# A change to a kernel

A Trainium2 kernel in Tile. Each change is traced through the code before it is run; then its result is given, and at the end why.

## The inputs

From the reference program:

~~~python
D_MODEL = 1024
BATCH = 1
SEQ = 1024
DEPTH = 2
HEAD_DIM = 64
N_HEADS = 4
GROUP_W = N_HEADS * HEAD_DIM
N_GROUPS = 4
D_MIX = N_GROUPS * GROUP_W
ROPE_THETA = 10000.0
ATT_BLOCK = 128
NEG = -1e30
LN_EPS = 1e-5
A_KV_HEADS = 2
A_WINDOW = 128
B_CONV = 4
B_CHUNK = 128
B_FBIAS_LO = 3.0
B_FBIAS_HI = 6.0
C_CHUNK = 64
C_EPS = 1e-6
CMP_LEN = 32
CMP_STRIDE = 16
SLC_LEN = 64
N_SEL = 8
NSA_WINDOW = 512
SLC_QBLOCK = 32
FORCE_SCORE = 1e6
DN_ALPHA = (2.0 * DEPTH) ** 0.25
DN_BETA = (8.0 * DEPTH) ** -0.25
SPLITS = (
    ('a_q', GROUP_W), ('a_k', A_KV_HEADS * HEAD_DIM), ('a_v', A_KV_HEADS * HEAD_DIM), ('a_z', GROUP_W),
    ('b_qk', 2 * GROUP_W), ('b_v', GROUP_W), ('b_if', 2 * N_HEADS), ('b_o', GROUP_W), ('b_z', GROUP_W),
    ('c_q', GROUP_W), ('c_f', GROUP_W), ('c_i', GROUP_W), ('c_z', GROUP_W),
    ('d_q', GROUP_W), ('d_kv', 6 * HEAD_DIM), ('d_g', 3 * N_HEADS), ('d_z', GROUP_W),
)
N_COLS = sum(size for _, size in SPLITS)
def setup_inputs(seed: int = 0) -> dict:
    key = jax.random.key(seed)
    ks = jax.random.split(key, 17)
    f32 = jnp.float32
    nrm = lambda k, shape, s: s * jax.random.normal(k, shape, f32)
    x = jax.random.normal(ks[0], (BATCH, SEQ, D_MODEL), f32)
    ln0_g = 1.0 + nrm(ks[1], (D_MODEL,), 0.02)
    ln0_b = nrm(ks[2], (D_MODEL,), 0.02)
    w_in = nrm(ks[3], (DEPTH, D_MODEL, N_COLS), D_MODEL ** -0.5)
    off_f = _col_offset('b_if') + N_HEADS
    b_in = nrm(ks[4], (DEPTH, N_COLS), 0.02)
    b_in = b_in.at[:, off_f:off_f + N_HEADS].add(jnp.linspace(B_FBIAS_LO, B_FBIAS_HI, N_HEADS, dtype=f32))
    a_sinks = nrm(ks[5], (DEPTH, N_HEADS), 0.5)
    b_conv_w = nrm(ks[6], (DEPTH, B_CONV, 2 * GROUP_W), B_CONV ** -0.5)
    b_conv_b = nrm(ks[7], (DEPTH, 2 * GROUP_W), 0.02)
    c_lb = nrm(ks[8], (DEPTH, GROUP_W), 0.5)
    c_norm_g = 1.0 + nrm(ks[9], (DEPTH, GROUP_W), 0.02)
    d_cmp_pe = nrm(ks[10], (DEPTH, 2, CMP_LEN, HEAD_DIM), 0.02)
    d_cmp_w1 = nrm(ks[11], (DEPTH, 2, CMP_LEN * HEAD_DIM, HEAD_DIM), (CMP_LEN * HEAD_DIM) ** -0.5)
    d_cmp_w2 = nrm(ks[12], (DEPTH, 2, HEAD_DIM, HEAD_DIM), HEAD_DIM ** -0.5)
    w_out = nrm(ks[13], (DEPTH, D_MIX, D_MODEL), DN_BETA * D_MIX ** -0.5)
    ln_g = 1.0 + nrm(ks[14], (DEPTH, D_MODEL), 0.02)
    ln_b = nrm(ks[15], (DEPTH, D_MODEL), 0.02)
    return {'x': x, 'ln0_g': ln0_g, 'ln0_b': ln0_b, 'w_in': w_in, 'b_in': b_in, 'a_sinks': a_sinks,
            'b_conv_w': b_conv_w, 'b_conv_b': b_conv_b, 'c_lb': c_lb, 'c_norm_g': c_norm_g,
            'd_cmp_pe': d_cmp_pe, 'd_cmp_w1': d_cmp_w1, 'd_cmp_w2': d_cmp_w2, 'w_out': w_out,
            'ln_g': ln_g, 'ln_b': ln_b}
def setup_inputs(seed=0):
    import zlib
    import numpy as np
    out = dict(_drawn_inputs(seed))
    spreads = {}
    factors = {'a_sinks': 8.0,
     'b_conv_b': 8.0,
     'c_lb': 6.222,
     'c_norm_g': 8.0,
     'd_cmp_pe': 8.0,
     'd_cmp_w1': 3.998}
    for name, (base, spread) in spreads.items():
        noise = np.random.default_rng([zlib.crc32(name.encode()), seed]).standard_normal(out[name].shape)
        drawn = base * np.exp(spread * noise) if base else spread * noise
        out[name] = jnp.asarray(drawn.astype(out[name].dtype))
    for name, factor in factors.items():
        out[name] = (out[name] * factor).astype(out[name].dtype)
    return out
~~~

## The kernel

This version passes the check below. Parts that the changes do not touch are left out, as marked.

~~~python
import math
from contextlib import ExitStack
import numpy as np
import concourse.bass as bass
import concourse.tile as tile
from concourse import mybir
from concourse._compat import with_exitstack
F32 = mybir.dt.float32
F32R = mybir.dt.float32r
BF16 = mybir.dt.bfloat16
I8 = mybir.dt.int8
AF = mybir.ActivationFunctionType
OP = mybir.AluOpType
AX = mybir.AxisListType
PSUM = bass.MemoryType.PSUM
T, D, DEPTH = 1024, 1024, 2
NT = T // 128
TH = T // 2
NTH = NT // 2
WB, AB, PB, PTB, PER_TILE = 6, 2, 6, 3, 1
SCALE_ORDER, SCALE_ACT = (1, 0, 3, 2), (1, 3)
HD, NH = 64, 4
NEG = -1e30
LN_EPS = 1e-5
C_EPS = 1e-6
ALPHA = (2.0 * DEPTH) ** 0.25
BIG = 2.0 ** 63
ROPE_THETA = 10000.0
N_CMP = 63
LEVELS = [1, 2, 4, 8, 16, 32, 64]
OFF = {}
# ... lines 32 to 37 left out
N_COLS = _o
def _r(name, a=0, n=None):
    return list(range(OFF[name] + a, OFF[name] + a + n))
def _perm(base):
    return [base + 64 * (2 * g + r) + d for r in range(2) for g in range(2) for d in range(64)]
_kv = OFF['d_kv']
CHUNKS = {
# ... lines 45 to 61 left out
CH_OFF = {}
_o = 0
for _n, _c in CHUNKS.items():
    CH_OFF[_n] = _o
    _o += len(_c)
assert _o == N_COLS
COL_ORDER = [c for v in CHUNKS.values() for c in v]
FEAT = ['dx', 'dz', 'cz', 'cf', 'cq', 'az', 'bz', 'bo', 'bq', 'bk']
FB = {}
# ... lines 71 to 74 left out
N_FB = _o
Y_ROWS = _perm(0) + list(range(256, 768)) + _perm(768)
# ... lines 77 to 80 left out
    lo = np.where(q[None, :] <= q[:, None], 0.0, NEG)
# ... lines 82 to 89 left out
    def tab(pos):
        ang = pos.astype(np.float32)[..., None] * inv
        cs, sn = np.cos(ang).astype(np.float32), np.sin(ang).astype(np.float32)
        return cs, sn
# ... lines 94 to 99 left out
    keep = np.where(forced | (j > cur), 0.0, 1.0)
    add = np.where(j > cur, NEG, np.where(forced, 1e6, 0.0))
# ... lines 102 to 123 left out
def bc(ap, n, axis):
    dims = [list(x) for x in ap.ap]
    dims.insert(1 + axis, [0, n])
    return bass.AP(tensor=ap.tensor, offset=ap.offset, ap=dims)
def raw(ap, off, dims):
    return bass.AP(tensor=ap.tensor, offset=ap.offset + off, ap=[list(ap.ap[0])] + [list(d) for d in dims])
@with_exitstack
def tile_hybrid(ctx, tc, I, out, dbg=None, depth=DEPTH):
    nc = tc.nc
    V, S, G, PE, SY = nc.vector, nc.scalar, nc.gpsimd, nc.tensor, nc.sync
    def f(ap):
        return ap.bitcast(F32)
    const = ctx.enter_context(tc.tile_pool(name="const", bufs=1))
    fix = ctx.enter_context(tc.tile_pool(name="fix", bufs=1))
    wp = ctx.enter_context(tc.tile_pool(name="wp", bufs=2))
    sm = ctx.enter_context(tc.tile_pool(name="sm", bufs=1))
    mp = ctx.enter_context(tc.tile_pool(name="mp", bufs=1))
    pj = ctx.enter_context(tc.tile_pool(name="pj", bufs=2, space=PSUM))
    psS = ctx.enter_context(tc.tile_pool(name="psS", bufs=3, space=PSUM))
    psT = ctx.enter_context(tc.tile_pool(name="psT", bufs=2, space=PSUM))
    dram = ctx.enter_context(tc.tile_pool(name="dram", bufs=2, space=bass.MemoryType.DRAM))
    psO = ctx.enter_context(tc.tile_pool(name="psO", bufs=1, space=PSUM))
    def cload(name, shape, q=SY):
        t_ = const.tile(shape, F32, name=name + "_sb")
        q.dma_start(t_, I[name])
        return t_
    def row_bc(src):
        return bass.AP(tensor=src.tensor, offset=src.offset, ap=[[0, 128], [1, src.shape[-1]]])
    acc = fix.tile([128, NTH, D], F32, tag="acc", name="acc")
    SY.dma_start(acc[:, 0, :], I['x'][0:128, :])
    ident = cload('ident', [128, 128])
    S.preload_act_table_set("natural_log_exp_and_others")
    def norm(x_t, gb, spread=False, dst=None):
        st = sm.tile([128, 2, 6], F32, tag="st", name="st", bufs=2)
        for j in range(2):
            V.bn_stats(out=st[:, j, :], in_=x_t[:, j * 512:(j + 1) * 512])
        mv = sm.tile([128, 2], F32, tag="mv", name="mv", bufs=2)
        V.bn_aggr(out=mv, in_=st)
        ve = sm.tile([128, 4], F32, tag="ve", name="ve", bufs=2)
        V.tensor_scalar(ve[:, 0:1], mv[:, 1:2], LN_EPS, None, op0=OP.add)
        S.activation(out=ve[:, 1:2], in_=ve[:, 0:1], func=AF.Ln)
        S.activation(out=ve[:, 2:3], in_=ve[:, 1:2], func=AF.Exp, scale=-0.5)
        V.tensor_tensor(ve[:, 1:2], ve[:, 2:3], ve[:, 2:3], op=OP.mult)
        V.tensor_tensor(ve[:, 1:2], ve[:, 1:2], ve[:, 0:1], op=OP.mult)
        V.tensor_scalar(ve[:, 1:2], ve[:, 1:2], -0.5, 1.5, op0=OP.mult, op1=OP.add)
        V.tensor_tensor(ve[:, 3:4], ve[:, 1:2], ve[:, 2:3], op=OP.mult)
        if spread:
            V.scalar_tensor_tensor(ve[:, 0:1], mv[:, 0:1], -1.0, ve[:, 3:4], op0=OP.mult, op1=OP.mult)
            S.activation(out=x_t, in_=x_t, func=AF.Identity, scale=ve[:, 3:4], bias=ve[:, 0:1])
            V.tensor_tensor(x_t, x_t, gb[0], op=OP.mult)
            G.tensor_tensor(x_t, x_t, gb[1], op=OP.add)
            return
        for j in range(2 if dst is not None else 1):
            c_ = slice(j * 512, (j + 1) * 512) if dst is not None else slice(0, D)
            V.scalar_tensor_tensor(x_t[:, c_], x_t[:, c_], mv[:, 0:1], gb[0][:, c_], op0=OP.subtract, op1=OP.mult)
            V.scalar_tensor_tensor(x_t[:, c_], x_t[:, c_], ve[:, 3:4], gb[1][:, c_], op0=OP.mult, op1=OP.add)
            if dst is not None:
                (SY if j else S).dma_start(dst[:, c_], x_t[:, c_])
    def load_gb(g, b, tag=None):
        if tag is not None:
            gb2 = mp.tile([128, 2, D], F32, tag=tag, name="gb2")
            gb = [gb2[:, 0, :], gb2[:, 1, :]]
        else:
            gb = [mp.tile([128, D], F32, tag="P", name="gb", bufs=PB) for _ in range(2)]
        SY.dma_start(gb[0], row_bc(g))
        SY.dma_start(gb[1], row_bc(b))
        return gb
    gb0 = load_gb(I['ln0_g'], I['ln0_b'])
    for t in range(1, NTH):
        S.dma_start(acc[:, t, :], I['x'][t * 128:(t + 1) * 128, :])
    cos = cload('cos', [128, NT, 32], S)
    sin = cload('sin', [128, NT, 32], S)
    masks = const.tile([128, 3, 128], F32R, name="masks_r")
    cmask = const.tile([128, NT, 64], F32R, name="cmask_r")
    identr = const.tile([128, 128], F32R, name="ident_r")
    rowok = const.tile([128, 1], F32, name="rowok_sb")
    rope_e = const.tile([32, 2, 64], F32, name="rope_e_sb")
    impk = const.tile([128, NTH, 2, 16], F32, name="impk_sb")
    lvm = const.tile([128, 7, 64], I8, name="lvm_i8")
    sel = const.tile([128, 1024], F32R, name="sel_sb")
    rowsel = const.tile([128, 8], F32, name="rowsel_sb")
    ones = const.tile([128, 128], F32, name="ones")
    G.memset(ones, 1.0)
    c_eps = const.tile([128, 1], F32, name="c_eps")
    G.memset(c_eps, C_EPS)
    G.tensor_copy(identr, ident)
    def load_consts():
        for name, dst in (('masks', masks), ('cmask', cmask), ('lvm', lvm), ('sel', sel)):
            d2 = dst.rearrange("p a b -> p (a b)") if len(dst.shape) == 3 else dst
            n = d2.shape[1]
            m_ = mp.tile([128, 1024], F32, tag="P", name="m_", bufs=PB)
            SY.dma_start(m_[:, :n], I[name] if len(I[name].shape) == 2 else I[name].rearrange("p a b -> p (a b)"))
            G.tensor_copy(d2, m_[:, :n])
        for name, dst in (('rowok', rowok), ('rope_e', rope_e), ('impk', impk), ('rowsel', rowsel)):
            SY.dma_start(dst, I[name])
    hT = {}
    def to_feature(h_t, t):
        for j in range(2):
            ps = pj.tile([128, 512], F32, tag="pj", name="ps_t")
            for i in range(4):
                PE.transpose(ps[:, i * 128:(i + 1) * 128], h_t[:, (4 * j + i) * 128:(4 * j + i + 1) * 128], ident)
            hi = hT['hi'][:, 4 * j:4 * j + 4, t * 128:(t + 1) * 128]
            lo = hT['lo'][:, 4 * j:4 * j + 4, t * 128:(t + 1) * 128]
            p3 = ps.rearrange("p (a b) -> p a b", a=4)
            S.copy(out=hi, in_=p3)
            V.tensor_tensor(lo, p3, f(hi), op=OP.subtract)
    def load_piece(src, n, nk=2, w=None):
        if w is None:
            w = wp.tile([128, 2, 552], F32R, tag="W", name="w_split", bufs=WB)
        wr = wp.tile([128, 552], F32, tag="wraw", name="w_raw", bufs=2)
        hi, lo, raw_ = w[:, 0, :nk * n], w[:, 1, :nk * n], wr[:, :nk * n]
        SY.dma_start(raw_, src)
        S.copy(out=hi, in_=raw_)
        G.tensor_tensor(lo, raw_, f(hi), op=OP.subtract)
        if nk == 1:
            return hi, lo
        return hi.rearrange("p (k n) -> p k n", k=nk), lo.rearrange("p (k n) -> p k n", k=nk)
    def load_in(l, ch):
        n = len(CHUNKS[ch])
        o = 8 * CH_OFF[ch]
        return [load_piece(I['w_in'][l, :, o + 2 * q_ * n:o + 2 * (q_ + 1) * n], n) for q_ in range(4)]
    def proj_tok(l, ch, evac, before=None):
        n = len(CHUNKS[ch])
        W = load_in(l, ch)
        bias = wp.tile([128, 276], F32, tag="bias", name="bias", bufs=1)
        SY.dma_start(bias[:, :n], row_bc(I['b_row'][l, CH_OFF[ch]:CH_OFF[ch] + n]))
        for t in range(NTH):
            if before is not None:
                before(t)
            ps = pj.tile([128, 512], F32, tag="pj", name="ps_p")
            for k in range(8):
                a = hT['hi'][:, k, t * 128:(t + 1) * 128]
                b = hT['lo'][:, k, t * 128:(t + 1) * 128]
                hi, lo = W[k // 2][0][:, k % 2, :], W[k // 2][1][:, k % 2, :]
                PE.matmul(ps[:, :n], a, hi, start=(k == 0), stop=False)
                PE.matmul(ps[:, :n], a, lo, start=False, stop=False)
                PE.matmul(ps[:, :n], b, hi, start=False, stop=(k == 7))
            evac(t, ps[:, :n], bias)
    def proj_feat(l, ch, evac):
        n = len(CHUNKS[ch])
        W = load_in(l, ch)
        for m in range(n // 128):
            ps = pj.tile([128, 512], F32, tag="pj", name="ps_f")
            for k in range(8):
                a = W[k // 2][0][:, k % 2, m * 128:(m + 1) * 128]
                b = W[k // 2][1][:, k % 2, m * 128:(m + 1) * 128]
                x1 = hT['hi'][:, k, :]
                x2 = hT['lo'][:, k, :]
                PE.matmul(ps, a, x1, start=(k == 0), stop=False)
                PE.matmul(ps, a, x2, start=False, stop=False)
                PE.matmul(ps, b, x1, start=False, stop=(k == 7))
            evac(m, ps)
    def sigmoid_to(e, src, nb):
        S.activation(out=e, in_=src, func=AF.Exp, scale=-1.0, bias=nb)
        V.tensor_scalar(e, e, BIG, None, op0=OP.min)
        S.activation(out=e, in_=e, func=AF.Ln, bias=1.0)
        S.activation(out=e, in_=e, func=AF.Exp, scale=-1.0)
    def rope(dst, src, H, ctab, stab, P=128, twice=False):
        t1 = sm.tile([128, 4, 64], F32, tag="rp1", name="rp1")[:P, :H]
        t2 = sm.tile([128, 4, 64], F32, tag="rp2", name="rp2")[:P, :H]
        G.tensor_tensor(t1.rearrange("p h (z d) -> p (h z) d", z=2), src.rearrange("p h (z d) -> p (h z) d", z=2),
                        bc(ctab, 2 * H, 0), op=OP.mult)
        sb = bc(stab, H, 0)
        G.tensor_tensor(t2[:, :, 0:32], src[:, :, 32:64], sb, op=OP.mult)
        G.tensor_tensor(t2[:, :, 32:64], src[:, :, 0:32], sb, op=OP.mult)
        if twice:
            t1, t2 = bc(t1, 2, 1), bc(t2, 2, 1)
        G.tensor_tensor(dst[..., 0:32], t1[..., 0:32], t2[..., 0:32], op=OP.subtract)
        G.tensor_tensor(dst[..., 32:64], t1[..., 32:64], t2[..., 32:64], op=OP.add)
    def stack_k(src, dst, P, w, extra=None):
        H = src.shape[1]
        ps = psT.tile([64, 4, 128], F32, tag="T", name="ps_k")
        for h in range(H):
            PE.transpose(ps[:, h, :P], src[:, h, :], ident[:P, :P])
        S.copy(out=dst[0:64], in_=ps[:, :H, :w])
        if extra is not None:
            S.copy(out=extra, in_=ps[:, 0, :w])
        V.tensor_tensor(dst[64:128], ps[:, :H, :w], f(dst[0:64]), op=OP.subtract)
    def stack_q(q_t):
        ps = psT.tile([128, 512], F32, tag="T", name="ps_q")
        for h in range(NH):
            PE.transpose(ps[:, h * 128:(h + 1) * 128], q_t[:, 128 * h:128 * h + 128], ident)
        A1 = mp.tile([128, 4, 128], F32R, tag="A1", name="A1", bufs=AB)
        A2 = mp.tile([128, 4, 128], F32R, tag="A2", name="A2", bufs=AB)
        a1 = A1.rearrange("p a b -> p (a b)")
        S.activation(out=a1, in_=ps, func=AF.Copy, scale=HD ** -0.5)
        V.scalar_tensor_tensor(A2.rearrange("p a b -> p (a b)"), ps, HD ** -0.5, f(a1), op0=OP.mult, op1=OP.subtract)
        return A1, A2
    def scores(i, k0, A1, A2, kcols, Kblk, weigh, win, sink=None, A3=None):
        nk = i + 1 - k0
# ... lines 314 to 316 left out
        stt = sm.tile([128, 4, 2, 4], F32, tag="stt", name="stt", bufs=3)
        P = []
        for c, (a, b) in enumerate(cuts):
# ... lines 320 to 322 left out
            Pc = [mp.tile([128, 2, 512], F32, tag="P", name="P", bufs=PB) for _ in range(2)]
            P.append(Pc)
            for h0 in range(0, NH, hb):
                Sp = psS.tile([128, 512], F32, tag="S", name="S_ps")[:, :hb * n].rearrange("p (h k) -> p h k", h=hb)
# ... lines 327 to 351 left out
        nm, sums, scl, tmp = (stt[:, z, 0:len(cuts), :] for z in range(4))
# ... lines 353 to 376 left out
    def values(sc, Vt, O, first, last):
        k0, cuts, P = sc
        nk = cuts[-1][1] // 128
        for c, (a, b) in enumerate(cuts):
            for kb in range(a // 128, b // 128):
                ps = psT.tile([128, 4, 128], F32, tag="T", name="ps_pt")
                for h in range(NH):
                    PE.transpose(ps[:, h, :], P[c][h // 2][:, h % 2, kb * 128 - a:kb * 128 - a + 128], ident)
                PT = mp.tile([128, 4, 128], F32, tag="PT", name="PT", bufs=PTB)
# ... lines 386 to 393 left out
    lay, hd = {}, {}
    def groups(stage):
        l, hf = stage // 2, stage % 2
        T0 = NTH * hf
        if hf == 0:
            fb = sm.tile([128, 2, N_FB], F32, tag="fb", name="fb", bufs=2)
# ... lines 400 to 403 left out
        gi = sm.tile([128, NTH, 20], F32, tag="gi", name="gi")
        def pb(ch, m):
            j = FB[ch] + m
            return fb[:, 0, j:j + 1], fb[:, 1, j:j + 1]
        def new_y():
            return mp.tile([128, 2, 2, TH], F32R, tag="Y", name="Y")
        def y_split(Y, t, yf):
            y3 = yf.rearrange("p (a b) -> p a b", a=2)
            hi = Y[:, 0, :, t * 128:(t + 1) * 128]
            S.copy(out=hi, in_=y3)
            G.tensor_tensor(Y[:, 1, :, t * 128:(t + 1) * 128], y3, f(hi), op=OP.subtract)
        last = stage == 2 * depth - 1
        def load_out(grp, keep=(None,) * 4):
            return [load_piece(I['w_out'][l, grp, j], 512, 1, keep[j]) for j in range(4)]
        def out_proj(grp, Y, first, W=None, tiles=range(NTH), more=None):
            W = W or load_out(grp)
            for t in tiles:
                for c2 in range(2):
                    ps = pj.tile([128, 512], F32, tag="pj", name="ps_o")
# ... lines 423 to 436 left out
            if dbg is not None and l == 0:
                yb = mp.tile([128, 2, TH], F32, tag="P", name="dbg_y", bufs=PB)
                V.tensor_tensor(yb, f(Y[:, 0]), f(Y[:, 1]), op=OP.add)
                SY.dma_start(dbg[hf, :, 2 * grp:2 * grp + 2, :], yb)
        def proj_silu(ch, Z, scale=None):
            def ev(m, ps):
                b, nb = pb(ch, m)
                z = Z[:, m, :]
                sigmoid_to(z, ps, nb)
                if scale is not None:
                    V.tensor_scalar(z, z, scale(m), None, op0=OP.mult)
                V.scalar_tensor_tensor(z, ps, b, z, op0=OP.add, op1=OP.mult)
            proj_feat(l, ch, ev)
        def new_z(nm):
            return mp.tile([128, 2, TH], F32, tag="Z", name=nm, bufs=2)
        def ev_q(dst):
            def ev(t, ps, bias):
                qt = sm.tile([128, 4, 64], F32, tag="qt", name="qt")
                V.tensor_tensor(qt, ps.rearrange("p (h d) -> p h d", h=4), bias[:, :256].rearrange("p (h d) -> p h d", h=4),
                                op=OP.add)
                rope(dst[:, t, :].rearrange("p (h z d) -> p h z d", h=4, z=2), qt, 4, cos[:, T0 + t, :], sin[:, T0 + t, :],
                     twice=True)
            return ev
        def ev_kv(dst, Vt, extra=None, rest=None, T1=T0):
            def ev(t, ps, bias):
                kt = sm.tile([128, 2, 64], F32, tag="qt", name="kt")
                V.tensor_tensor(kt.rearrange("p a b -> p (a b)"), ps[:, 0:128], bias[:, 0:128], op=OP.add)
                V.tensor_tensor(Vt[:, T1 + t].rearrange("p a b -> p (a b)"), ps[:, 128:256], bias[:, 128:256], op=OP.add)
                if rest is not None:
                    V.tensor_tensor(rest[:, t, :], ps[:, 256:276], bias[:, 256:276], op=OP.add)
                kr = sm.tile([128, 2, 64], F32, tag="kr", name="kr")
                rope(kr, kt, 2, cos[:, T0 + t, :], sin[:, T0 + t, :])
                c_ = slice((T1 + t) * 128, (T1 + t + 1) * 128)
                stack_k(kr, dst[:, 0:2, c_], 128, 128, extra=None if extra is None else extra[0:64, c_])
            return ev
        def group_D():
            hT['hi'] = fix.tile([128, 8, TH], F32R, tag="hThi", name="hT_hi")
            hT['lo'] = fix.tile([128, 8, TH], F32R, tag="hTlo", name="hT_lo")
            def bring(t):
                if stage == 0:
                    h_t = acc[:, t, :]
                    norm(h_t, gb0)
                else:
                    h_t = mp.tile([128, D], F32, tag="P", name="h_t", bufs=PB)
                    SY.dma_start(h_t, hd[hf][t])
                to_feature(h_t, t)
            if hf == 0:
                lay['Vd'] = mp.tile([128, NT, 2, 64], F32, tag="Vd", name="Vd")
                lay['KD'] = mp.tile([128, 3, T], F32R, tag="KD", name="KD")
                for j in range(2):
                    oh = mp.tile([16, 512], F32, tag="P", name="oh", bufs=PB)
                    SY.dma_start(oh, I['onehot'][:, 512 * j:512 * j + 512])
                    G.tensor_copy(lay['KD'][64:80, 2, 512 * j:512 * j + 512], oh)
                lay['vc'] = sm.tile([64, 64], F32, tag="vc", name="vc")
                G.memset(lay['vc'], 0.0)
                lay['Kc'] = sm.tile([128, 1, 64], F32R, tag="Kc", name="Kc")
                lay['xtail'] = sm.tile([128, 16], F32, tag="xtail", name="xtail")
            Vd, KD, vc, Kc, xtail = (lay[k] for k in ('Vd', 'KD', 'vc', 'Kc', 'xtail'))
            qd = mp.tile([128, NTH, 512], F32, tag="q", name="qd")
            proj_tok(l, 'dq', ev_q(qd), bring)
            if stage == 0:
                load_consts()
            yield
            XT = mp.tile([128, 2, 544], F32, tag="ca", name="XT")
            SY.dma_start(XT[:, :, 528:544], I['pe'][l])
            kv_rows = (slice(0, 64), slice(64, 128))
            if hf == 1:
                for z, rows in enumerate(kv_rows):
                    G.tensor_copy(XT[rows, z, 0:16], xtail[rows])
            def ev_dx(m, ps):
                b, nb = pb('dx', 0)
                for z, rows in enumerate(kv_rows):
                    S.activation(out=XT[rows, z, 16:528], in_=ps[rows], func=AF.Identity, bias=b[rows])
                    if hf == 0:
                        G.tensor_copy(xtail[rows], XT[rows, z, 512:528])
                V.tensor_copy(XT[64:128, 0, 0:528], XT[0:64, 0, 16:544])
                S.copy(out=XT[0:64, 1, 0:528], in_=XT[64:128, 1, 16:544])
            proj_feat(l, 'dx', ev_dx)
            yield
            w1 = [mp.tile([128, 16, 64], F32, tag="P", name="w1", bufs=PB) for _ in range(2)]
            for z in range(2):
                SY.dma_start(w1[z], I['w1'][l, :, z])
            w2 = sm.tile([128, 64], F32, tag="w2", name="w2")
            SY.dma_start(w2, I['w2'][l])
            nb_, x0, pc = (31, 16, 32) if hf == 0 else (32, 0, 33)
            Hps = psO.tile([128, 256], F32, tag="O", name="Hps")
# ... lines 523 to 526 left out
            hb = sm.tile([128, 1], F32, tag="hb", name="hb")
            V.tensor_copy(hb, Hps[:, pc:pc + 1])
            hx = sm.tile([128, 32], F32, tag="hx", name="hx")
            V.tensor_scalar(hx, Hps[:, 0:32], hb[:, 0:1], None, op0=OP.add)
            hs = sm.tile([128, 32], F32, tag="hs", name="hs")
            sigmoid_to(hs, hx, 0.0)
            V.tensor_tensor(hx, hx, hs, op=OP.mult)
            c_ps = [psS.tile([32, 64], F32, tag="S", name="c_ps") for _ in range(2)]
# ... lines 535 to 537 left out
            kc = sm.tile([32, 2, 64], F32, tag="Ad", name="kc")
            G.memset(kc, 0.0)
            V.tensor_copy(kc[0:nb_, 0, :], c_ps[0][0:nb_, :])
            rope(kc[:, 1:2, :], kc[:, 0:1, :], 1, rope_e[:, hf, 0:32], rope_e[:, hf, 32:64], P=32)
            stack_k(kc[:, 1:2, :], Kc[:, :, 32 * hf:32 * hf + 32], 32, 32)
            proj_tok(l, 'dkv', ev_kv(KD, Vd, KD[:, 2, :], gi))
            gs = sm.tile([128, NTH, NH, 3], F32, tag="gs", name="gs")
            gsv = gs.rearrange("p t a b -> p t (a b)")
            S.activation(out=gsv, in_=gi[:, :, 0:12], func=AF.Exp, scale=-1.0)
            V.tensor_scalar(gsv, gsv, 1.0, None, op0=OP.add)
            V.reciprocal(gsv, gsv)
            yield
            Y = new_y()
            nc_ = 32 * (hf + 1)
            yield 'mix'
            def front(t):
# ... lines 554 to 556 left out
                if hf == 1:
                    A3 = mp.tile([80, 4, 128], F32R, tag="A3", name="A3", bufs=AB)
                    G.tensor_copy(A3[0:64], f(A2[0:64]))
                Sc = psS.tile([128, 512], F32, tag="S", name="Sc")
# ... lines 561 to 565 left out
                cs = sm.tile([128, 4, 4], F32, tag="cs", name="cs")
                V.tensor_reduce(out=cs[:, 0, :], in_=Sc3, axis=AX.X, op=OP.max)
                Pc = sm.tile([128, 4, 64], F32, tag="Ad", name="Pc")
# ... lines 569 to 577 left out
                if hf == 1:
                    pn = sm.tile([128, 65], F32, tag="pn", name="pn")
# ... lines 580 to 583 left out
                    im = sm.tile([128, 4, 16], F32, tag="im", name="im")
# ... lines 585 to 597 left out
            def middle(t, fr):
                A1, A2, A3, Pc, im, win = fr
                if hf == 1:
                    mt = psT.tile([128, 128], F32, tag="T", name="mt")
# ... lines 602 to 605 left out
                pcT = psT.tile([64, 4, 128], F32, tag="T", name="pcT")
                for h in range(NH):
                    PE.transpose(pcT[0:nc_, h, :], Pc[:, h, :nc_], ident)
                PcT = mp.tile([128, 4, 128], F32, tag="PT", name="PcT", bufs=PTB)
                S.copy(out=PcT[0:nc_], in_=pcT[0:nc_])
                O = psO.tile([128, 256], F32, tag="O", name="O")
# ... lines 612 to 621 left out
            for t in range(NTH):
# ... lines 623 to 629 left out
                yf = sm.tile([128, 256], F32, tag="yf", name="yf", bufs=2)
# ... lines 631 to 635 left out
        def group_C():
            Vc = mp.tile([128, NTH, 256], F32, tag="Vrec", name="Vc")
            proj_tok(l, 'ci', lambda t, ps, bias: V.tensor_tensor(Vc[:, t, :], ps, bias[:, :256], op=OP.add))
            yield
            if hf == 0:
                cg = sm.tile([128, 2], F32, tag="cg", name="cg")
                SY.dma_start(cg, I['cng'][l])
                lb = sm.tile([128, 2, 8], F32, tag="lb", name="lb")
# ... lines 644 to 658 left out
                lay['St'] = sm.tile([128, 2, 64], F32, tag="St", name="St")
            cg, lb, St = lay['cg'], lay['lb'], lay['St']
            KQ = mp.tile([128, 2, NTH, 2, 128], F32, tag="KQ", name="KQ")
            ca = mp.tile([128, NTH, 2, 128], F32, tag="ca", name="ca")
            def ev_cf(m, ps):
                b, nb = pb('cf', m)
                s = ca[:, :, m, :]
                sigmoid_to(s, ps.rearrange("p (c t) -> p c t", c=4), nb)
                V.tensor_scalar(s, s, lb[:, m, 7:8], lb[:, m, 6:7], op0=OP.mult, op1=OP.add)
                V.tensor_scalar(KQ[:, 0, :, m, :], s, -1.0, 1.0, op0=OP.mult, op1=OP.add)
                V.tensor_scalar(s, s, 1.0 / BIG, None, op0=OP.max)
                S.activation(out=s, in_=s, func=AF.Ln)
# ... lines 671 to 675 left out
            def ev_cq(m, ps):
                b, nb = pb('cq', m)
                s, p3 = KQ[:, 1, :, m, :], ps.rearrange("p (c t) -> p c t", c=4)
                sigmoid_to(s, p3, nb)
                V.scalar_tensor_tensor(s, p3, b, s, op0=OP.add, op1=OP.mult)
# ... lines 681 to 685 left out
            Y = new_y()
            yield 'mix'
            def front(c):
                a2 = ca[:, c].rearrange("p m t -> p (m t)")
                E = [mp.tile([128, 4, 256], F32, tag="P", name="E", bufs=PB) for _ in range(2)]
# ... lines 691 to 702 left out
                qe = sm.tile([128, 256], F32, tag="qe", name="qe", bufs=2)
                S.activation(out=qe, in_=a2, func=AF.Exp)
                dec = sm.tile([128, 2], F32, tag="dec", name="dec", bufs=3)
# ... lines 706 to 715 left out
                Ad = sm.tile([128, 2, 2, 64], F32, tag="Ad", name="Ad")
                for part in range(2):
                    SAB = [psS.tile([128, 4, 2, 64], F32, tag="S", name="S_ab") for _ in range(2)]
# ... lines 719 to 742 left out
                Af = mp.tile([128, 2, 2, 128], F32, tag="A1", name="Af", bufs=AB)
# ... lines 744 to 751 left out
            for c in range(NTH):
# ... lines 753 to 756 left out
                if i < NT - 1:
                    kt_ps = psT.tile([128, 256], F32, tag="T", name="kt_ps")
                    for ct in range(2):
                        PE.transpose(kt_ps[:, ct * 128:(ct + 1) * 128], E[1][:, 3, ct * 128:(ct + 1) * 128], ident)
                    kh = sm.tile([128, 4, 64], F32, tag="kh", name="kh")
                    S.copy(out=kh.rearrange("p a b -> p (a b)"), in_=kt_ps)
                O = psO.tile([128, 256], F32, tag="O", name="Oc")
# ... lines 764 to 774 left out
                if i < NT - 1:
                    s_ps = psT.tile([128, 2, 64], F32, tag="T", name="s_ps")
# ... lines 777 to 787 left out
                sq = sm.tile([128, 256], F32, tag="sq", name="sq")
                S.activation(out=sq, in_=O, func=AF.Square)
                ms = psT.tile([128, 256], F32, tag="T", name="ms")
# ... lines 791 to 796 left out
                yf = sm.tile([128, 256], F32, tag="yf", name="yfc", bufs=2)
# ... lines 798 to 802 left out
        def group_A():
            if hf == 0:
                lay['Va'] = mp.tile([128, NTH + 1, 2, 64], F32, tag="Va", name="Va")
                lay['KA'] = mp.tile([128, 2, TH + 128], F32R, tag="KA", name="KA")
                lay['sk'] = sm.tile([128, 2, NH], F32, tag="sk", name="sk")
# ... lines 808 to 815 left out
            qa = mp.tile([128, NTH, 512], F32, tag="q", name="qa")
# ... lines 817 to 821 left out
            Y = new_y()
            yield 'mix'
            def front(t):
                i = T0 + t
                A1, A2 = stack_q(qa[:, t, :])
                k0 = max(0, i - 1)
                return scores(i, k0, A1, A2,
                              lambda h, a, b: KA[:, h // 2, 128 * (k0 - T0 + 1) + a:128 * (k0 - T0 + 1) + b], None,
                              None, 128, sink=sk)
            fr = front(0)
            yield 'front'
            for t in range(NTH):
# ... lines 834 to 836 left out
                O = psO.tile([128, 256], F32, tag="O", name="Oa")
                values(sc, lambda kb, g: Va[:, kb - T0 + 1, g, :], O, True, True)
                yf = sm.tile([128, 256], F32, tag="yf", name="yfa", bufs=2)
# ... lines 840 to 849 left out
        def group_B():
            Vb = mp.tile([128, NTH, NH, 65], F32, tag="Vrec", name="Vb")
            G.memset(Vb[:, :, :, 64:65], 1.0)
            def ev_bv(t, ps, bias):
                V.tensor_tensor(Vb[:, t, :, 0:64], ps.rearrange("p (h d) -> p h d", h=4),
                                bias[:, :256].rearrange("p (h d) -> p h d", h=4), op=OP.add)
            proj_tok(l, 'bv', ev_bv)
            yield
            QK = mp.tile([128, 4, TH], F32, tag="KQ", name="QK")
            if hf == 0:
                lay['cw'] = sm.tile([128, 4, 5], F32, tag="cw", name="cw")
                SY.dma_start(lay['cw'], I['convw'][l])
                lay['ct'] = sm.tile([128, 4, 3], F32, tag="ctail", name="ctail")
                G.memset(lay['ct'], 0.0)
                lay['Cs'] = sm.tile([128, 2, 2, 65], F32, tag="Cs", name="Cs")
                G.memset(lay['Cs'], 0.0)
                lay['m'] = sm.tile([128, 1], F32, tag="mcar", name="mcar")
            cw, ctail, Cs, mcar = lay['cw'], lay['ct'], lay['Cs'], lay['m']
            def ev_conv(base):
                def ev(m, ps):
                    j = base + m
                    b, nb = pb('bq' if base == 0 else 'bk', m)
                    if m == 0:
                        lay['xc'] = mp.tile([128, 2, 3 + TH], F32, tag="ca", name="xc")
                    xc = lay['xc'][:, m, :]
                    G.tensor_copy(xc[:, 0:3], ctail[:, j, :])
                    S.activation(out=xc[:, 3:], in_=ps, func=AF.Identity, bias=b)
                    if hf == 0:
                        G.tensor_copy(ctail[:, j, :], xc[:, TH:TH + 3])
                    a_ = QK[:, j, :]
                    V.tensor_scalar(a_, xc[:, 3:], cw[:, j, 3:4], cw[:, j, 4:5], op0=OP.mult, op1=OP.add)
                    for tap in range(3):
                        V.scalar_tensor_tensor(a_, xc[:, tap:tap + TH], cw[:, j, tap:tap + 1], a_, op0=OP.mult, op1=OP.add)
                    s = xc[:, 3:]
                    sigmoid_to(s, a_, 0.0)
                    V.scalar_tensor_tensor(a_, a_, (HD ** -0.5 if base == 0 else 1.0), s, op0=OP.mult, op1=OP.mult)
                return ev
            def gate_z():
                Zb = new_z("Zb")
                proj_silu('bz', Zb)
                return Zb
            def gate_o(Zb):
                sb = mp.tile([128, 2, TH], F32, tag="ca", name="sb")
                def ev_bo(m, ps):
                    b, nb = pb('bo', m)
                    s = sb[:, m, :]
                    sigmoid_to(s, ps, nb)
                    G.tensor_tensor(Zb[:, m, :], Zb[:, m, :], s, op=OP.mult)
                proj_feat(l, 'bo', ev_bo)
# ... lines 899 to 902 left out
            lf = mp.tile([128, 4, 128], F32, tag="PT", name="lf", bufs=PTB)
# ... lines 904 to 913 left out
            r_ps = psT.tile([128, 2, 128], F32, tag="T", name="r_ps")
            for z in range(2):
                PE.transpose(r_ps[:, z, :], lf[:, z, :], ident)
            R = mp.tile([128, 4, 128], F32, tag="A2", name="R", bufs=AB)
            rB, rU, rM, rE = (R[:, z, :] for z in range(4))
            rk = sm.tile([128, 4], F32, tag="rk", name="rk")
            rk2 = sm.tile([128, 2, 128], F32, tag="hb4", name="rk2")
            RH = sm.tile([128, 128], F32R, tag="RH", name="RH")
# ... lines 922 to 935 left out
            RB = mp.tile([128, 6, 128], F32R, tag="RB", name="RB")
# ... lines 937 to 943 left out
            u_ps = psT.tile([128, 2, 128], F32, tag="T", name="u_ps")
            PE.transpose(u_ps[:, 0, :], rU, ident)
            PE.transpose(u_ps[:, 1, :], rB, ident)
            uc = sm.tile([128, 2, 4, 4], F32, tag="uc", name="uc")
# ... lines 948 to 955 left out
            Y = new_y() if not last else None
            yield 'mix'
            def front(c):
                i = T0 + c
                cs_ = slice(c * 128, (c + 1) * 128)
                SW = [psS.tile([128, 512], F32, tag="S", name="SW") for _ in range(2)]
# ... lines 962 to 971 left out
                W = mp.tile([128, 4, 128], F32, tag="A1", name="Wb", bufs=AB)
# ... lines 973 to 975 left out
                wl = sm.tile([128, 2, 4], F32, tag="wl", name="wl", bufs=3)
                G.tensor_copy(wl[:, 0, :], W[:, :, 127])
                PTb = mp.tile([128, 4, 128], F32, tag="PT", name="PTb", bufs=PTB)
# ... lines 979 to 982 left out
                xb = psT.tile([128, 2, 128], F32, tag="T", name="xb")
                PE.matmul(xb, sel[:, 512 + c * 128:512 + (c + 1) * 128], RB[:, 4:6, :], start=True, stop=True)
                WE = sm.tile([128, 2, 128], F32, tag="sq", name="WE")
                S.activation(out=WE, in_=xb, func=AF.Exp)
                G.tensor_copy(wl[:, 1, 0:2], WE[:, :, 127])
                if i > 0:
                    qw = sm.tile([128, 2, 128], F32, tag="qe", name="qw", bufs=2)
                    G.tensor_tensor(qw, QK[:, 0:2, cs_], WE, op=OP.mult)
                return PTb, qw, wl
            if l < depth - 1:
                hd[hf] = dram.tile([NTH, 128, D], F32, tag=f"hs{hf}", name=f"hs{hf}")
            def finish(t, gb):
                dst = out[(T0 + t) * 128:(T0 + t + 1) * 128, :] if l == depth - 1 else hd[hf][t]
                if T0 + t == NT - 1 and l == depth - 1:
                    norm(acc[:, t, :], gb, dst=dst)
                else:
                    norm(acc[:, t, :], gb, spread=True)
                    SY.dma_start(dst, acc[:, t, :])
            def mixed(c, fr, hb):
                i = T0 + c
                PTb, qw, wl = fr
                ND = psO.tile([128, NH, 65], F32, tag="O", name="ND")
# ... lines 1005 to 1009 left out
                dn = sm.tile([128, 2, NH], F32, tag="dn", name="dn", bufs=2)
# ... lines 1011 to 1015 left out
            def gated(c, hb, Zb):
                h_ps = psT.tile([128, 2, 128], F32, tag="T", name="h_ps")
                for p in range(2):
                    PE.transpose(h_ps[:, p, :], hb[:, 2 * p:2 * p + 2, :].rearrange("p a b -> p (a b)"), ident)
                if Zb is None:
                    Zb = gate_z()
                    gate_o(Zb)
                yf = sm.tile([128, 256], F32, tag="yf", name="yfb", bufs=2)
                V.tensor_tensor(yf.rearrange("p (a b) -> p a b", a=2), h_ps, Zb[:, :, c * 128:(c + 1) * 128], op=OP.mult)
                return Zb, yf
            def state(c, wl):
# ... lines 1027 to 1029 left out
                kt_ps = psT.tile([128, 256], F32, tag="T", name="ktb_ps")
                for p in range(2):
                    PE.transpose(kt_ps[:, p * 128:(p + 1) * 128], QK[:, 2 + p, c * 128:(c + 1) * 128], ident)
                kw = sm.tile([128, 4, 64], F32, tag="kh", name="kw")
                V.tensor_tensor(kw, kt_ps.rearrange("p (h d) -> p h d", h=4),
                                wl[:, 0, :].unsqueeze(2).to_broadcast([128, 4, 64]), op=OP.mult)
                s_ps = psT.tile([128, 2, 65], F32, tag="T", name="sb_ps")
# ... lines 1037 to 1048 left out
            if last:
                hbs = mp.tile([128, NTH, NH, 64], F32, tag="P", name="hbs", bufs=PB)
# ... lines 1051 to 1057 left out
            if last:
                gb = load_gb(I['ln_g'][l], I['ln_b'][l])
                k3 = mp.tile([128, 3, 2, 512], F32R, tag="KD", name="wo_k")
                k1 = mp.tile([128, 2, 512], F32R, tag="Vd", name="wo_v")
                WA, WB_ = load_out(0), load_out(1, [k3[:, 0], k3[:, 1], k3[:, 2], k1])
                for c in range(NTH):
                    YB = mp.tile([128, 2, 2, 128], F32R, tag="P", name="YB", bufs=PB)
# ... lines 1065 to 1071 left out
            for c in range(NTH):
# ... lines 1073 to 1075 left out
                hb = sm.tile([128, NH, 64], F32, tag="hb4", name="hb4")
# ... lines 1077 to 1087 left out
    def norm_ahead(t):
        if t == 0:
            lay['gb'] = load_gb(I['ln0_g'], I['ln0_b'])
            hd[1] = dram.tile([NTH, 128, D], F32, tag="hs1", name="hd1")
        h_t = mp.tile([128, D], F32, tag="P", name="h_a", bufs=PB)
        SY.dma_start(h_t, I['x'][(NTH + t) * 128:(NTH + t + 1) * 128, :])
        norm(h_t, lay['gb'], spread=True)
        SY.dma_start(hd[1][t], h_t)
    def projections(g_, n):
        for _ in range(n):
            if next(g_) == 'mix':
                return True
        return False
# ... lines 1101 to 1115 left out
def prep(inputs):
    g = {k: np.asarray(v) for k, v in inputs.items()}
    L = g['w_in'].shape[0]
# ... lines 1119 to 1132 left out
    def pairs(v):
        lo, hi = v[:, :, :16], v[:, :, 16:]
        kv = [np.concatenate([lo[:, 0], hi[:, 0]], 2), np.concatenate([hi[:, 1], lo[:, 1]], 2)]
        return np.ascontiguousarray(np.stack(kv, 1).swapaxes(2, 3).swapaxes(1, 2))
# ... lines 1137 to 1141 left out
def build(arrays, depth=DEPTH, debug=False):
    import concourse.bacc as _bacc
    nc = _bacc.Bacc("TRN2", target_bir_lowering=False, num_devices=1, dynamic_dma_scratch_size=1024)
    I = {k: nc.dram_tensor(f"in_{k}", v.shape, mybir.dt.from_np(v.dtype), kind="ExternalInput").ap()
         for k, v in arrays.items()}
    out = nc.dram_tensor("out_0", [T, D], F32, kind="ExternalOutput").ap()
    dbg = nc.dram_tensor("dbg", [2, 128, 8, TH], F32, kind="ExternalOutput").ap() if debug else None
    with tile.TileContext(nc, schedule_with_timeline_sim=True) as tc:
        tile_hybrid(tc, I, out, dbg=dbg, depth=depth)
    return nc
def kernel(**inputs):
    from concourse.bass_utils import run_bass_kernel_spmd as _run
    arrays = prep(inputs)
    nc = build(arrays)
    r = _run(nc, [{f"in_{k}": v for k, v in arrays.items()}], core_ids=[0])
    return np.asarray(r.results[0]["out_0"]).reshape(1, T, D)
~~~

## The check

Each version is built for the chip and then run in the instruction-level simulator with its race detector on. The run must end, and the outputs must be finite and agree with the reference within bounds. A version can fail by a data race, a semaphore race, a deadlock, NaN or inf, wrong values, a read of memory that it has not written, or a refusal by the build. The simulator fills memory that was never written with NaN and refuses most reads of bytes that still belong to an earlier tile. Tile gives a tile its slot at its first write; tiles of one tag take their slots in the order in which the code first writes them, while other ready work may be reordered; a deadlock over slots is found when the kernel is built.

## Change 1, to the kernel above

~~~diff
--- before.py
+++ after.py
@@ -152,15 +152,23 @@
     acc = fix.tile([128, NTH, D], F32, tag="acc", name="acc")
     SY.dma_start(acc[:, 0, :], I['x'][0:128, :])
     ident = cload('ident', [128, 128])
+    first_raw, splits = [], {}
     S.preload_act_table_set("natural_log_exp_and_others")
-    def norm(x_t, gb, spread=False, dst=None):
-        st = sm.tile([128, 2, 6], F32, tag="st", name="st", bufs=2)
-        for j in range(2):
-            V.bn_stats(out=st[:, j, :], in_=x_t[:, j * 512:(j + 1) * 512])
+    def norm(x_t, gb, spread=False, dst=None, halves=False, sums=False):
         mv = sm.tile([128, 2], F32, tag="mv", name="mv", bufs=2)
-        V.bn_aggr(out=mv, in_=st)
         ve = sm.tile([128, 4], F32, tag="ve", name="ve", bufs=2)
-        V.tensor_scalar(ve[:, 0:1], mv[:, 1:2], LN_EPS, None, op0=OP.add)
+        if sums:
+            junk = mp.tile([128, D], F32, tag="P", name="junk", bufs=PB)
+            S.activation(out=junk, in_=x_t, func=AF.Identity, accum_out=mv[:, 1:2])
+            V.tensor_scalar(mv[:, 0:1], mv[:, 1:2], 1.0 / D, None, op0=OP.mult)
+            S.activation(out=junk, in_=x_t, func=AF.Square, scale=-1.0, bias=mv[:, 0:1], accum_out=ve[:, 1:2])
+            V.tensor_scalar(ve[:, 0:1], ve[:, 1:2], 1.0 / D, LN_EPS, op0=OP.mult, op1=OP.add)
+        else:
+            st = sm.tile([128, 2, 6], F32, tag="st", name="st", bufs=2)
+            for j in range(2):
+                V.bn_stats(out=st[:, j, :], in_=x_t[:, j * 512:(j + 1) * 512])
+            V.bn_aggr(out=mv, in_=st)
+            V.tensor_scalar(ve[:, 0:1], mv[:, 1:2], LN_EPS, None, op0=OP.add)
         S.activation(out=ve[:, 1:2], in_=ve[:, 0:1], func=AF.Ln)
         S.activation(out=ve[:, 2:3], in_=ve[:, 1:2], func=AF.Exp, scale=-0.5)
         V.tensor_tensor(ve[:, 1:2], ve[:, 2:3], ve[:, 2:3], op=OP.mult)
@@ -173,22 +181,29 @@
             V.tensor_tensor(x_t, x_t, gb[0], op=OP.mult)
             G.tensor_tensor(x_t, x_t, gb[1], op=OP.add)
             return
-        for j in range(2 if dst is not None else 1):
-            c_ = slice(j * 512, (j + 1) * 512) if dst is not None else slice(0, D)
+        halves = halves or dst is not None
+        for j in range(2 if halves else 1):
+            c_ = slice(j * 512, (j + 1) * 512) if halves else slice(0, D)
             V.scalar_tensor_tensor(x_t[:, c_], x_t[:, c_], mv[:, 0:1], gb[0][:, c_], op0=OP.subtract, op1=OP.mult)
             V.scalar_tensor_tensor(x_t[:, c_], x_t[:, c_], ve[:, 3:4], gb[1][:, c_], op0=OP.mult, op1=OP.add)
             if dst is not None:
                 (SY if j else S).dma_start(dst[:, c_], x_t[:, c_])
-    def load_gb(g, b, tag=None):
+    def load_gb(g, b, tag=None, q=SY):
         if tag is not None:
             gb2 = mp.tile([128, 2, D], F32, tag=tag, name="gb2")
             gb = [gb2[:, 0, :], gb2[:, 1, :]]
         else:
             gb = [mp.tile([128, D], F32, tag="P", name="gb", bufs=PB) for _ in range(2)]
-        SY.dma_start(gb[0], row_bc(g))
-        SY.dma_start(gb[1], row_bc(b))
+        q.dma_start(gb[0], row_bc(g))
+        q.dma_start(gb[1], row_bc(b))
         return gb
-    gb0 = load_gb(I['ln0_g'], I['ln0_b'])
+    gb0 = load_gb(I['ln0_g'], I['ln0_b'], q=S)
+    for j in range(2):
+        w_ = mp.tile([128, 2, 512], F32, tag="P", name="w_raw0", bufs=PB)
+        for z in range(2):
+            o_ = 8 * CH_OFF['dq'] + (2 * j + z) * 512
+            SY.dma_start(w_[:, z, :], I['w_in'][0, :, o_:o_ + 512])
+            first_raw.append(w_[:, z, :])
     for t in range(1, NTH):
         S.dma_start(acc[:, t, :], I['x'][t * 128:(t + 1) * 128, :])
     cos = cload('cos', [128, NT, 32], S)
@@ -227,21 +242,28 @@
             p3 = ps.rearrange("p (a b) -> p a b", a=4)
             S.copy(out=hi, in_=p3)
             V.tensor_tensor(lo, p3, f(hi), op=OP.subtract)
-    def load_piece(src, n, nk=2, w=None):
+    def load_piece(src, n, nk=2, w=None, raw_=None):
         if w is None:
             w = wp.tile([128, 2, 552], F32R, tag="W", name="w_split", bufs=WB)
-        wr = wp.tile([128, 552], F32, tag="wraw", name="w_raw", bufs=2)
-        hi, lo, raw_ = w[:, 0, :nk * n], w[:, 1, :nk * n], wr[:, :nk * n]
-        SY.dma_start(raw_, src)
+        hi, lo = w[:, 0, :nk * n], w[:, 1, :nk * n]
+        if raw_ is None:
+            raw_ = wp.tile([128, 552], F32, tag="wraw", name="w_raw", bufs=2)[:, :nk * n]
+            SY.dma_start(raw_, src)
         S.copy(out=hi, in_=raw_)
-        G.tensor_tensor(lo, raw_, f(hi), op=OP.subtract)
+        splits['last'] = G.tensor_tensor(lo, raw_, f(hi), op=OP.subtract)
         if nk == 1:
             return hi, lo
         return hi.rearrange("p (k n) -> p k n", k=nk), lo.rearrange("p (k n) -> p k n", k=nk)
     def load_in(l, ch):
         n = len(CHUNKS[ch])
         o = 8 * CH_OFF[ch]
-        return [load_piece(I['w_in'][l, :, o + 2 * q_ * n:o + 2 * (q_ + 1) * n], n) for q_ in range(4)]
+        W = []
+        for q_ in range(4):
+            W.append(load_piece(I['w_in'][l, :, o + 2 * q_ * n:o + 2 * (q_ + 1) * n], n,
+                                raw_=first_raw.pop(0) if first_raw else None))
+            if q_ == 0:
+                splits[ch] = splits['last']
+        return W
     def proj_tok(l, ch, evac, before=None):
         n = len(CHUNKS[ch])
         W = load_in(l, ch)
@@ -449,8 +471,11 @@
             proj_feat(l, ch, ev)
         def new_z(nm):
             return mp.tile([128, 2, TH], F32, tag="Z", name=nm, bufs=2)
-        def ev_q(dst):
+        def ev_q(dst, keep=None):
             def ev(t, ps, bias):
+                if keep is not None:
+                    V.tensor_tensor(keep[:, t, :], ps, bias[:, :256], op=OP.add)
+                    return
                 qt = sm.tile([128, 4, 64], F32, tag="qt", name="qt")
                 V.tensor_tensor(qt, ps.rearrange("p (h d) -> p h d", h=4), bias[:, :256].rearrange("p (h d) -> p h d", h=4),
                                 op=OP.add)
@@ -475,7 +500,7 @@
             def bring(t):
                 if stage == 0:
                     h_t = acc[:, t, :]
-                    norm(h_t, gb0)
+                    norm(h_t, gb0, halves=(t == 0), sums=(t > 0))
                 else:
                     h_t = mp.tile([128, D], F32, tag="P", name="h_t", bufs=PB)
                     SY.dma_start(h_t, hd[hf][t])
@@ -483,19 +508,19 @@
             if hf == 0:
                 lay['Vd'] = mp.tile([128, NT, 2, 64], F32, tag="Vd", name="Vd")
                 lay['KD'] = mp.tile([128, 3, T], F32R, tag="KD", name="KD")
+                lay['vc'] = sm.tile([64, 64], F32, tag="vc", name="vc")
+                G.memset(lay['vc'], 0.0)
+                lay['Kc'] = sm.tile([128, 1, 64], F32R, tag="Kc", name="Kc")
+                lay['xtail'] = sm.tile([128, 16], F32, tag="xtail", name="xtail")
+            def block_rows():
                 for j in range(2):
                     oh = mp.tile([16, 512], F32, tag="P", name="oh", bufs=PB)
                     SY.dma_start(oh, I['onehot'][:, 512 * j:512 * j + 512])
                     G.tensor_copy(lay['KD'][64:80, 2, 512 * j:512 * j + 512], oh)
-                lay['vc'] = sm.tile([64, 64], F32, tag="vc", name="vc")
-                G.memset(lay['vc'], 0.0)
-                lay['Kc'] = sm.tile([128, 1, 64], F32R, tag="Kc", name="Kc")
-                lay['xtail'] = sm.tile([128, 16], F32, tag="xtail", name="xtail")
             Vd, KD, vc, Kc, xtail = (lay[k] for k in ('Vd', 'KD', 'vc', 'Kc', 'xtail'))
             qd = mp.tile([128, NTH, 512], F32, tag="q", name="qd")
-            proj_tok(l, 'dq', ev_q(qd), bring)
-            if stage == 0:
-                load_consts()
+            qk = mp.tile([128, NTH, 256], F32, tag="P", name="q_keep", bufs=PB) if stage == 0 else None
+            proj_tok(l, 'dq', ev_q(qd, qk), bring)
             yield
             XT = mp.tile([128, 2, 544], F32, tag="ca", name="XT")
             SY.dma_start(XT[:, :, 528:544], I['pe'][l])
@@ -541,6 +566,16 @@
             rope(kc[:, 1:2, :], kc[:, 0:1, :], 1, rope_e[:, hf, 0:32], rope_e[:, hf, 32:64], P=32)
             stack_k(kc[:, 1:2, :], Kc[:, :, 32 * hf:32 * hf + 32], 32, 32)
             proj_tok(l, 'dkv', ev_kv(KD, Vd, KD[:, 2, :], gi))
+            if stage == 0:
+                with tc.issue_after(splits['dkv'].ins):
+                    for t in range(NTH):
+                        rope(qd[:, t, :].rearrange("p (h z d) -> p h z d", h=4, z=2), qk[:, t, :].rearrange("p (h d) -> p h d", h=4),
+                             4, cos[:, T0 + t, :], sin[:, T0 + t, :], twice=True)
+                        if t == 0:
+                            load_consts()
+            if hf == 0:
+                with tc.issue_after(splits['dkv'].ins):
+                    block_rows()
             gs = sm.tile([128, NTH, NH, 3], F32, tag="gs", name="gs")
             gsv = gs.rearrange("p t a b -> p t (a b)")
             S.activation(out=gsv, in_=gi[:, :, 0:12], func=AF.Exp, scale=-1.0)
~~~

### Trace

1. The hunks in order:
   - Setup: new Python names `first_raw` and `splits`.
   - `norm`: a `sums` branch with tile `junk` (tag P, 4 KiB per partition), accumulator outputs into `mv[:, 1:2]` and `ve[:, 1:2]`, and a `halves` flag.
   - `load_gb`: a queue argument; `gb0` now goes on the scalar queue.
   - Two `w_raw0` tiles (tag P, 4 KiB each) preload the four `dq` weight pieces.
   - `load_piece` / `load_in`: accept a preloaded `raw_` and record the Pool subtraction in `splits`.
   - `ev_q`: with `keep`, stores unroped q.
   - `bring`: `halves` for t = 0, `sums` for t = 1..3.
   - `group_D`: onehot rows move into `block_rows`, new `q_keep` (tag P), `load_consts()` leaves its place before the first `yield`.
   - After `proj_tok(l, 'dkv', ...)`: rope of the four q tiles, `load_consts()` inside that loop at t = 0, then `block_rows()` for hf 0.

2. Arithmetic of the `sums` branch. `Identity` with `accum_out=mv[:, 1:2]` gives the row sum. `mv[:, 0:1]` becomes sum / 1024. `Square` with scale -1 and bias mean gives (mean - x)^2, whose sum lands in `ve[:, 1:2]`. Then `ve[:, 0:1]` = sum / 1024 + 1e-5, the same biased variance plus epsilon that the other branch forms. `ve[:, 1:2]` is overwritten by the `Ln` only after that read. The Trainium skill's ScalarE tables page says the accumulator output adds the fp32 results along the free dimension. All operands are F32 in SBUF with 128 partitions. `x_t` is not altered, since both outputs go to `junk`. This closes as equal up to rounding.

3. `halves` at t = 0. Trips j = 0, 1 cover columns 0:512 and 512:1024, and `dst` is None, so no DMA is issued. For the final norm, `dst` is given and `halves` becomes True, as before. Closed.

4. The preload. For `dq`, n = 256, since `bias[:, :256]` is added to `ps[:, :n]`. The passing code loads piece q_ from `o + 2*q_*n` = o + 512 q_. The new loop takes (2j + z) * 512, giving 0, 512, 1024, 1536. `first_raw` holds four [128, 512] views, and nk * n = 512 matches `hi`. Is `dq` the first call of `load_piece`? Stage 0 of `group_D` calls `proj_tok(l, 'dq', ...)` before its first yield, and its other projections follow. The stage driver is left out, but no earlier call is printed. The list is empty after four pops. Closed on the printed lines.

5. Slots of tag P, PB = 6, in order of first write: gb0 two, `w_raw0` two, `q_keep` at `evac(0)`, and `junk` for t = 1, which makes six. `junk` for t = 2 needs a release. The `w_raw0` tiles are last read by `S.copy` and the Pool subtraction in `load_in`, which stands before every trip and needs only the DMAs and free W slots (four of `WB` = 6). The first junk also frees after its two activations. So t = 2 and t = 3 get slots. After t = 3 gb0 is released.

6. Slots later in `group_D`: `w1` takes two while `q_keep` holds one. The rope loop reads `qk` at t = 0 and then `load_consts` takes `m_` four times. With `q_keep` live there are five slots left, and each `m_` is freed by its Pool copy. The later rope trips take no P tile. The two `oh` tiles free likewise. No cycle over slots appears.

7. `issue_after(splits['dkv'].ins)`. The entry is set at q_ = 0 of `load_in(l, 'dkv')`, called by the `proj_tok` that comes just before both blocks. At stage 2 the key is overwritten by that stage's own instruction. The edges point to an earlier Pool instruction, so nothing waits on a later one. Closed.

8. q data. `keep[:, t, :]` is [128, 256] and takes ps + bias. The rope loop reads it as [128, 4, 64] with `cos[:, T0 + t, :]`, T0 = 0, and writes `qd[:, t, :]`. The printed users of the roped q come after `yield 'mix'`. `KD[64:80, 2, ...]` is disjoint in partitions from the `extra[0:64, c_]` writes. Closed.

9. The moved `load_consts`. It writes `masks`, `cmask`, `lvm`, `sel` through `G.tensor_copy(d2, m_[:, :n])` and `rowok`, `rope_e`, `impk`, `rowsel` through `SY.dma_start(dst, I[name])`. Question: is any of these read between the old place and the new one? Old place: right after `proj_tok(l, 'dq', ...)`. New place: after `proj_tok(l, 'dkv', ...)`. Between them stands the compressed-key code:
   `rope(kc[:, 1:2, :], kc[:, 0:1, :], 1, rope_e[:, hf, 0:32], rope_e[:, hf, 32:64], P=32)`
   At stage 0, hf = 0, this reads `rope_e[:, 0, 0:32]` as `ctab` in the first Pool multiply and `rope_e[:, 0, 32:64]` as `stab` in the two that follow.

10. Does another writer fill `rope_e` first? The declaration is `rope_e = const.tile([32, 2, 64], F32, name="rope_e_sb")`, a bare tile, not a `cload`. The only printed write is the loop of `load_consts`, and the diff adds none. The left-out lines of `group_D` before this point surround the Hps and c_ps matmuls; they belong to code that relied on the loader having run. Within the diff the only call of `load_consts` is in the `if t == 0` of the rope loop, several statements after the read.

11. Could Tile move the load ahead of the read? Dependencies are recorded in program order by access history. The read is recorded with no earlier write, so it has no producer to wait for, and the later DMA becomes a write after that read. The DMA must therefore wait for the Pool multiplies. The read meets bytes that nothing wrote, on every schedule. `rope_e` does not even own a slot at that moment, because its first write comes later.

12. Consequence if the read ran on: NaN fill would enter `t1` and `t2`, then `kc[:, 1:2, :]`, then `Kc` by `stack_k`, and then the compressed scores. The first event is still the read itself.

13. Other constants: `rowok` may be read in the left-out lines; this is not guessed at. `cmask`, `masks`, `sel` and `impk` have no printed read before the new place.

14. Weighing: norm arithmetic, preload, slots, ordering edges and q deferral close. The certain fault is stage 0's read of `rope_e` ahead of its only write. The forecast is a read of memory never written, whether it is met as the slotless tile at build or as the read in the simulator.

Verdict before the run: it reads memory that it has not written, or goes out of bounds (chance of passing: 3 in 100).

### Result

The version read memory that it had not written, or went out of bounds.

~~~text
RuntimeError: Attempt to read data for sbuf tensor rope_e_sb_110 (id: 18) accessed memory that's uninitialized
~~~

## Trying a fix

Steps 9 to 11 found it: the message's `rope_e_sb_110` (id: 18) is the `rope_e` tile, read before its only printed write. That DMA must precede the compressed-key rope. Moving the staging-free loop to setup also covers step 13's `rowok`, while the staged copies stay deferred.

~~~diff
--- before.py
+++ after.py
@@ -230,6 +230,6 @@
             SY.dma_start(m_[:, :n], I[name] if len(I[name].shape) == 2 else I[name].rearrange("p a b -> p (a b)"))
             G.tensor_copy(d2, m_[:, :n])
-        for name, dst in (('rowok', rowok), ('rope_e', rope_e), ('impk', impk), ('rowsel', rowsel)):
-            SY.dma_start(dst, I[name])
+    for name, dst in (('rowok', rowok), ('rope_e', rope_e), ('impk', impk), ('rowsel', rowsel)):
+        SY.dma_start(dst, I[name])
     hT = {}
     def to_feature(h_t, t):
~~~

Dedented, the four DMAs are recorded once during setup, so the stage 0 rope has a producer to wait for. Their tiles belong to the single-buffer `const` pool, so no P slot or SBUF space is added. The staged `masks`, `cmask`, `lvm` and `sel` still load late; a left-out driver line that runs another group's reads earlier could expose a second fault. That is unlikely, and the remaining traced parts close. Chance of passing: 87 in 100.

The patched version passed the check.

The pass confirms that recording the `rope_e` load before its read cures the fault; the other three moved tables, `rowok` included, were not tested alone, and the patched version was not run on a chip. The patch gives up the deferral of all four direct loads, which now stand even earlier than in the passing kernel. Calling that loop before stage 0's first `yield` would also do.

## Why change 1 failed

A read traced with no earlier write has no producer to wait for, as the code and the check show. The passing kernel was protected by `load_consts()` standing before the first `yield`.

A chip can be harmed too (not run): stray bytes would serve as cosines and sines, spoiling columns 0 to 30 of the first layer's `Kc` unless they happened to equal the table. Column 31 comes from a zeroed row of `kc`, so finite bytes leave it zero.

The trace in hindsight. The forecast was right, and steps 9 to 11 decided it.

Step 11 adds that `rope_e` "does not even own a slot at that moment". The message reports an uninitialized read of an SBUF tensor, so the build went through and the built program gave the tensor an address; when its slot was given, the message does not show. That also settles step 14's doubt between build and simulator.

Step 8 says "The printed users of the roped q come after `yield 'mix'`". No reader of `qd` is printed in `group_D`; the start of `front` is left out. Step 4 rests partly on the left-out driver. So does step 6's count of five free slots, since `norm_ahead`, whose calls are left out, takes P tiles too. Step 10 guesses at the left-out lines. The patched version's pass supports the deferred q and the preload, which it keeps, and shows that no deadlock over slots arises.

To carry over. When a loader that fills several constant tiles is moved later, list every tile it writes and look for a read of each between the old place and the new one, small tables included.
